# A change to a kernel

A Trainium2 kernel in raw Bass. Each change is traced through the code before it is run; then its result is given, and at the end why.

## The inputs

From the reference program:

~~~python
D_MODEL = 1024
BATCH = 1
SEQ = 256
DEPTH = 1
CHUNK = 64
MEM_LEN = 256
CONV_DIM = D_MODEL
CONV_WIDTH = 3
SB_HEADS = 16
SB_HEAD_DIM = 64
SB_DIM = SB_HEADS * SB_HEAD_DIM
SB_BLOCK = 128
X_HEADS = 4
X_HEAD_DIM = 256
X_DIM = X_HEADS * X_HEAD_DIM
N_BRANCH = 3
D_FF = 4 * D_MODEL
EPS = 1e-6
IN_SPLITS = [CONV_DIM, CONV_DIM, CONV_DIM, SB_DIM, SB_DIM, SB_DIM, X_DIM, N_BRANCH * D_MODEL]
IN_COLS = int(sum(IN_SPLITS))
DEPTH_2 = 2
FOX_HEADS = 8
FOX_HEAD_DIM = 64
FOX_WIDTH = FOX_HEADS * FOX_HEAD_DIM
RET_HEADS = 4
RET_HEAD_DIM = 128
RET_WIDTH = RET_HEADS * RET_HEAD_DIM
MIX_WIDTH = FOX_WIDTH + RET_WIDTH
IN_COLS_2 = 3 * FOX_WIDTH + FOX_HEADS + 4 * RET_WIDTH
D_FF_2 = 4 * D_MODEL
Q_BLOCK = 128
RET_CHUNK = 128
ROPE_BASE = 10000.0
LN_EPS = 1e-5
GN_EPS = 1e-5
DEEPNORM_ALPHA = (2 * DEPTH_2) ** 0.25
DEEPNORM_BETA = (8 * DEPTH_2) ** -0.25
_drawn_inputs = setup_inputs
def setup_inputs(seed=0):
    out = dict(first_inputs(seed))
    for name, value in second_inputs(seed + 1).items():
        if name != "x":
            out[name + "_2"] = value
    return out
def setup_inputs(seed=0):
    import zlib
    import numpy as np
    out = dict(_drawn_inputs(seed))
    spreads = {}
    factors = {'g_mix': 2.689,
     'g_mem': 8.0,
     'q_norm_g': 8.0,
     'k_norm_g': 8.0,
     'g_mlp': 3.034,
     'ret_gn_g_2': 8.0}
    for name, (base, spread) in spreads.items():
        noise = np.random.default_rng([zlib.crc32(name.encode()), seed]).standard_normal(out[name].shape)
        drawn = base * np.exp(spread * noise) if base else spread * noise
        out[name] = __import__('jax').numpy.asarray(drawn.astype(out[name].dtype))
    for name, factor in factors.items():
        out[name] = (out[name] * factor).astype(out[name].dtype)
    return out
~~~

## The kernel

This version passes the check below. Parts that the changes do not touch are left out, as marked.

~~~python
import numpy as np
import concourse.bass as bass
from concourse import mybir
from contextlib import ExitStack
F32 = mybir.dt.float32
F32R = mybir.dt.float32r
ALU = mybir.AluOpType
ACT = mybir.ActivationFunctionType
AX = mybir.AxisListType
P = 128
D = 1024
T = 256
KT = D // P
# ... lines 14 to 19 left out
GATED = {"sb": 36, "x": 44, "conv": 52}
WO1 = 60
# ... lines 22 to 37 left out
class Steps:
    def __init__(self, eng, sem, base=0):
        self.eng, self.sem, self.base, self.n = eng, sem, base, 0
    def mark(self, ins):
        ins.then_inc(self.sem, 1)
        self.n += 1
    def settle(self):
        self.eng.wait_ge(self.sem, self.base + self.n)
def build(nc, mem_t, x_t, x, w1, w2, wf, rows1, rows2, par1, par2, con1, con2, out):
    with ExitStack() as ctx:
        def sb(name, shape, dt=F32):
# ... lines 49 to 51 left out
        raw = sb("raw", [P, 2, HALF])
        w_hi = sb("w_hi", [P, 4, HALF], F32R)
        w_lo = sb("w_lo", [P, 4, HALF], F32R)
        H_hi, H_lo = sb("H_hi", [P, KT, T], F32R), sb("H_lo", [P, KT, T], F32R)
        R_hi, R_lo = sb("R_hi", [P, KT, T], F32R), sb("R_lo", [P, KT, T], F32R)
        Q_hi, Q_lo = sb("Q_hi", [P, KT, T], F32R), sb("Q_lo", [P, KT, T], F32R)
        B1, B2, B3 = (sb(f"B{i}", [P, KT, T]) for i in (1, 2, 3))
        B4 = sb("B4", [P, KT, T + 2])
        B5, B6, B7 = (sb(f"B{i}", [P, KT, T]) for i in (5, 6, 7))
        spb = sb("spb", [P, 2, 2, 384])
        soft = sb("soft", [P, 2, 384])
        staged = sb("staged", [P, 2, 512])
        sqh = sb("sqh", [P, 2, 512])
        rs = sb("rs", [P, 3, T])
        cst = sb("cst", [P, CONSTS1])
        par = sb("par", [P, PARAMS1])
        lpar = sb("lpar", [P, PARAMS2])
        small = sb("small", [P, 4, 16])
        fgate = sb("fgate", [P, 2, 16])
        ident, gt = cst[:, C_ID:C_ID + P], cst[:, C_GT:C_GT + P]
        le_one = cst[:, C_LE:C_LE + 2 * P]
        le, ones = cst[:, C_LE:C_LE + P], cst[:, C_ONE:C_ONE + P]
        past = cst[:, C_PAST:C_PAST + P]
        one_col = cst[:, C_ONE:C_ONE + 1]
        qs, ks = B1, B2
        vs = B3[:, :, :].rearrange("p a t -> p (a t)").rearrange("p (m n) -> p m n", m=2)
# ... lines 78 to 90 stand in the diff
        stats = rs[:, 0, 0:64].rearrange("p (m n) -> p m n", m=2)
        hid_s = spb[:, :, :, :].rearrange("p a b t -> p (a b t)")[:, 0:1024].rearrange(
            "p (a n) -> p a n", a=2)
        fq, fk = B1[:, 0:4, :], B1[:, 4:8, :]
        b3 = B3[:, :, :].rearrange("p a t -> p (a t)")
        fv = b3[:, 0:1024].rearrange("p (m n) -> p m n", m=2)
        rv = b3[:, 1024:2048].rearrange("p (m n) -> p m n", m=2)
        b4 = B4[:, :, :].rearrange("p a t -> p (a t)")
        inner = b4[:, 0:1536].rearrange("p (h n) -> p h n", h=4)
        rott = b4[:, 1536:2048].rearrange("p (h n) -> p h n", h=2)
        rq, rk = B5[:, 0:4, :], B5[:, 4:8, :]
        rg, ro = B6[:, 0:4, :], B6[:, 4:8, :]
        gsq, gr0 = B1[:, 0:4, :], B1[:, 4:8, :]
# ... lines 104 to 114 left out
        fpt = spb[:, 1, :, :]
        gps = ctx.enter_context(nc.psum_tensor("gps", [P, 4, 512], F32))
        aps = ctx.enter_context(nc.psum_tensor("aps", [P, 4, 512], F32))
        raw_loaded = [sem("raw_loaded0"), sem("raw_loaded1")]
        names = """in_loaded0 in_loaded1 mem_loaded x_loaded par_loaded con_loaded lpar_loaded out_stored
            hi_ready lo_ready gemm_done evac act_step dve_step pads
            nsq nsum nvar nlog nrow nt nhi nlo resid acc_ready sqsum rows_loaded
            t_sq t_var t_log t_z t_tr
            up_tr
            staged_free conv_y cv_hi cv_lo
# ... lines 125 to 131 stand in the diff
        block = ctx.enter_context(nc.Block())
        def acc(m, cp):
            return aps[:, 2 * m + cp, :]
        def wo_acc(m, cp):
            return gps[:, ((1, 2), (3, 0))[m][cp], :]
        def chunk(buf, m, j):
            return buf[:, m, 512 * j:512 * (j + 1)]
        def turned(m, j):
            return aps[:, 2 * m + j, :]
        def operand(buf, m, j):
            return buf[:, 4 * j:4 * j + 4, m * P:(m + 1) * P]
        def four(ap):
            return ap.rearrange("p (a t) -> p a t", a=4)
# ... lines 145 to 157 left out
        def _(sp):
            def load(h0, l, src, first=False, n=HALF):
                if not first:
                    sp.wait_ge(s["lo_ready"], h0 + (l - 1))
                sp.dma_start(raw[:, raw_slot(l), 0:n], src).then_inc(raw_loaded[raw_slot(l)], 16)
            for a in range(2):
                sp.dma_start(B6[:, 4 * a:4 * a + 4, :],
                             x_t[a * D // 2:(a + 1) * D // 2].rearrange("(k p) t -> p k t", p=P))\
# ... lines 166 to 168 left out
            load(0, 0, w1[0], first=True)
            load(0, 1, w1[1], first=True)
# ... lines 171 to 173 left out
            with sp.Fori(0, 17) as i:
                for a in range(2):
                    sp.wait_ge(s["lo_ready"], i * 2 + a + 3)
# ... lines 177 to 179 left out
            def load_main(first, last):
                with sp.Fori(first, last) as i:
                    for a in range(2):
                        sp.wait_ge(s["lo_ready"], i * 2 + a + 37)
# ... lines 184 to 186 left out
            sp.dma_start(g_mlp, rows1[0:1, :].to_broadcast([P, D])).then_inc(s["rows_loaded"], 16)
# ... lines 188 to 191 left out
            for ly in range(LAYERS):
                h0 = ly * HALVES2 + HALVES1
                def load_pair(i):
                    for a in range(2):
                        if i == 1:
                            load(h0, LF + a, wf[ly, a], n=32)
                        else:
                            sp.wait_ge(s["lo_ready"], h0 + 2 * i + a - 1)
# ... lines 200 to 218 left out
                with sp.Fori(13, HALVES2 // 2) as i:
                    for a in range(2):
                        sp.wait_ge(s["lo_ready"], i * 2 + (h0 + a - 1))
# ... lines 222 to 233 left out
        def _(act):
            st = Steps(act, s["act_step"])
            def split(h0, l, n=HALF, start=False):
                act.wait_ge(raw_loaded[raw_slot(l)], raw_count(h0, l))
                if not start:
                    act.wait_ge(s["gemm_done"], h0 + (l - 3))
                act.activation(w_hi[:, ring(l), 0:n], raw[:, raw_slot(l), 0:n], ACT.Copy)\
                   .then_inc(s["hi_ready"], 1)
# ... lines 242 to 244 left out
            def bank(l, ringsize=3):
                return gps[:, l % ringsize, :]
            def two(ap):
                return ap.rearrange("p (a t) -> p a t", a=2)
            def evac(dst, src, done, scale=1.0):
                act.wait_ge(s["gemm_done"], done)
                act.activation(dst, src, ACT.Copy, scale=scale).then_inc(s["evac"], 1)
# ... lines 252 to 289 left out
            def up(h, l, uu, par_, a, fresh=False):
                act.wait_ge(s["gemm_done"], h + (l + 1))
                if not fresh:
                    act.wait_ge(s["ffn_sq"], uu - 1)
                act.activation(staged[:, a, :], up_bank(par_, a), ACT.Relu)\
                   .then_inc(s["ffn_relu"], 1)
                act.wait_ge(s["ffn_relu"], uu + 1)
                t0 = 4 * par_ + 2 * a
                act.activation(Q_hi[:, t0:t0 + 2, :], two(staged[:, a, :]), ACT.Square)\
                   .then_inc(s["ffn_hi"], 1)
            def up_relu(h0, l0, ub, m):
                act.wait_ge(s["gemm_done"], h0 + (l0 + m + 1))
                if ub:
                    act.wait_ge(s["ffn_sq"], ub + m - 1)
                act.activation(staged[:, m, :], up_bank(0, m), ACT.Relu).then_inc(s["ffn_relu"], 1)
            def up_hi(n, ub, m):
                act.wait_ge(s["up_tr"], 2 * n + m + 1)
                act.activation(Q_hi[:, 0:4, m * P:(m + 1) * P], four(up_bank(0, m)), ACT.Copy)\
                   .then_inc(s["ffn_hi"], 1)
# ... lines 309 to 336 left out
            def sb_out(i):
                act.wait_ge(s["sb_o"], i + 1)
                act.activation(Q_hi[:, i, :], gps[:, 3, 0:T], ACT.Copy).then_inc(s["sb_ohi"], 1)
# ... lines 340 to 353 left out
            def head_squares(n):
                i = n % 4
                act.wait_ge(s["evac"], (MK + n if n < 4 else XQ + n - 4) + 1)
# ... lines 357 to 363 left out
            def cx_out(h):
                act.wait_ge(s["cx_o"], h + 1)
                act.activation(ox[:, 2 * h:2 * h + 2, :], two(aps[:, 2, :]), ACT.Copy)\
                   .then_inc(s["cx_oe"], 1)
            def cx_copy(h):
# ... lines 369 to 371 left out
                act.activation(xpt, aps[:, 3, :], ACT.Copy).then_inc(s["cx_pt"], 1)
# ... lines 373 to 385 left out
            rms_norm(0, B1, H_hi)
            for l in range(1, 4):
                split(0, l, start=True)
            staged_n = 0
            for h in range(FFN1):
                ps = bank(h)
                if h < SK:
                    i = h - SQ
                    evac(qs[:, 2 * i:2 * i + 2, :], two(ps), h + 1, scale=0.125)
                elif h < SV:
                    i = h - SK
                    evac(ks[:, 2 * i:2 * i + 2, :], two(ps), h + 1)
                elif h < CC:
                    if (h - SV) % 2:
                        for m in range(2):
                            evac(chunk(vs, m, (h - SV) // 2), bank(h - 1 + m), h + 1)
                elif h < CH:
                    i = h - CC
                    evac(u[:, 2 * i:2 * i + 2, 2:T + 2], two(ps), h + 1)
                elif h < MK:
                    if staged_n >= 2:
                        act.wait_ge(s["staged_free"], staged_n - 1)
                    evac(staged[:, staged_n % 2, :], ps, h + 1)
                    staged_n += 1
                elif h < MV or XQ <= h < XQ + 4:
                    i = h - (MK if h < MV else XQ)
                    evac((kx if h < MV else qx)[:, 2 * i:2 * i + 2, :], two(ps), h + 1)
                elif h < XQ:
                    if (h - MV) % 2:
# ... lines 415 to 435 stand in the diff
                        squares(B7, B5, 2 * a, 2 * a + 2, s["nsq"])
                if h == MEM0 + 2:
                    rms_norm(1, B4, R_hi)
                if SB0 <= h <= SB0 + 18 and h % 2 == 0:
                    t = (h - SB0) // 2
                    if t >= 2:
                        sb_out(t - 2)
                    if t < SB_PAIRS:
                        sb_softplus(t)
                    if 1 <= t <= SB_PAIRS:
# ... lines 446 to 452 left out
                if XQ <= h < XQ + 4:
                    i = h - XQ
                    act.wait_ge(s["gemm_done"], XQ)
                    act.wait_ge(s["conv_y"], i + 1)
                    act.activation(R_hi[:, 2 * i:2 * i + 2, :], y[:, 2 * i:2 * i + 2, :], ACT.Copy)\
# ... lines 458 to 467 left out
                if h == GATED["x"] - 1:
                    act.wait_ge(s["gemm_done"], h + 1)
                    for i in range(4):
                        act.activation(Q_hi[:, 2 * i:2 * i + 2, :], ox[:, 2 * i:2 * i + 2, :], ACT.Copy)\
                           .then_inc(s["ox_hi"], 1)
            mlp_norm()
            act.wait_ge(s["staged_free"], staged_n)
            ffn(0, FFN1, 0)
            for m in range(2):
                turn_hi(N_END, m, H_hi)
            split_gates(HALVES1, 0)
            for ly in range(LAYERS):
                h0 = ly * HALVES2 + HALVES1
                e0 = ly * EVACS2 + EVACS1
                def fox_softplus():
                    act.wait_ge(s["f_logit"], ly + 1)
                    fa = small[:, 0, :]
                    st.mark(act.activation(fa, fgate[:, 0, :], ACT.Abs))
                    st.settle()
                    st.mark(act.activation(fa, fa, ACT.Exp, scale=-1.0))
                    st.settle()
                    act.activation(fa, fa, ACT.Ln, bias=one_col).then_inc(s["f_sp"], 1)
                def fox_out(c):
                    act.wait_ge(s["fx_o"], ly * 8 + (2 * c + 2))
                    act.activation(Q_hi[:, c, :], aps[:, 3, 0:T], ACT.Copy).then_inc(s["fx_ohi"], 1)
                def fox_copy(h):
                    act.wait_ge(s["fx_t"], ly * 8 + (h + 1))
                    act.activation(fpt[:, h % 2, :], aps[:, 2, 0:384], ACT.Copy).then_inc(s["fx_pt"], 1)
# ... lines 496 to 503 left out
                for l in range(LWO):
                    ps = bank(l)
# ... lines 506 to 509 left out
                    elif l == LF + 1:
                        act.wait_ge(s["gemm_done"], done)
                        act.activation(gate_rows, gps[0:FOX_HEADS, LF % 3, 0:T], ACT.Copy)\
                           .then_inc(s["evac"], 1)
# ... lines 514 to 530 left out
                    if l == LFQ:
                        act.wait_ge(s["f_cols"], ly + 1)
                        act.activation(fgate[:, 0, :], gps[:, 3, 0:16], ACT.Copy).then_inc(s["f_gate"], 1)
# ... lines 534 to 542 left out
                    if l == LRG + 1:
# ... lines 544 to 548 left out
                        act.wait_ge(s["evac"], e0 + evac_count(l))
                        act.activation(rsig, rg, ACT.Sigmoid).then_inc(s["rg_sig"], 1)
# ... lines 551 to 559 left out
                        for b in range(2):
                            act.wait_ge(s["gn_y"], ly * 2 + (b + 1))
                            act.activation(Q_hi[:, 4 + 2 * b:6 + 2 * b, :], ro[:, 2 * b:2 * b + 2, :],
                                           ACT.Copy).then_inc(s["gn_hi"], 1)
# ... lines 564 to 571 left out
        def _(dve):
            st = Steps(dve, s["dve_step"])
            def split(h0, l, n=HALF):
                dve.wait_ge(s["hi_ready"], h0 + (l + 1))
                dve.tensor_tensor(w_lo[:, ring(l), 0:n], raw[:, raw_slot(l), 0:n],
                                  w_hi[:, ring(l), 0:n].bitcast(F32), ALU.subtract)\
                   .then_inc(s["lo_ready"], 1)
            def two(ap):
                return ap.rearrange("p (a t) -> p a t", a=2)
            def rsqrt(ps, scale, eps, v, r0, a, r, ready, log, count, done, between=None):
                dve.tensor_scalar(v, ps, scale, eps, ALU.mult, ALU.add).then_inc(ready, 1)
# ... lines 583 to 648 left out
            def sum_done(n, m, j, last):
                if m == 0:
                    dve.wait_ge(s["acc_ready"], 2 * n + j + 1)
                else:
                    dve.wait_ge(s["gemm_done"], last - 1 + j)
            def mlp_norm(last):
# ... lines 655 to 657 left out
                def rooted(m):
                    dve.wait_ge(s["t_sq"], 2 * m + 2)
                    st.settle()
                    dve.tensor_scalar(stats[:, m, 14:15], stats[:, m, 20:21], stats[:, m, 21:22],
                                      EPS_RMS, ALU.add, ALU.add).then_inc(s["t_var"], 1)
# ... lines 663 to 677 left out
            def layer_norm(n, out, hi, lo, last):
# ... lines 679 to 690 left out
                def finished(m, j):
                    t = chunk(X, m, j)
                    dve.scalar_tensor_tensor(t, t, stats[:, m, 17:18], b_row[:, 512 * j:512 * (j + 1)],
                                             ALU.mult, ALU.add).then_inc(s["t_z"], 1)
# ... lines 695 to 718 left out
            def up(uu, par_, a):
                t0 = 4 * par_ + 2 * a
                dve.wait_ge(s["ffn_relu"], uu + 1)
                dve.tensor_tensor(hid_s[:, a, :], staged[:, a, :], staged[:, a, :], ALU.mult)\
                   .then_inc(s["ffn_sq"], 1)
                dve.wait_ge(s["ffn_sq"], uu + 1)
                dve.wait_ge(s["ffn_hi"], uu + 1)
                dve.tensor_tensor(Q_lo[:, t0:t0 + 2, :], two(hid_s[:, a, :]),
                                  Q_hi[:, t0:t0 + 2, :].bitcast(F32), ALU.subtract)\
                   .then_inc(s["hidden"], 1)
            def up_square(ub, m):
                dve.wait_ge(s["ffn_relu"], ub + m + 1)
                dve.tensor_tensor(hid_s[:, m, :], staged[:, m, :], staged[:, m, :], ALU.mult)\
                   .then_inc(s["ffn_sq"], 1)
            def up_lo(ub, m):
                dve.wait_ge(s["ffn_hi"], ub + m + 1)
                t = Q_lo[:, 0:4, m * P:(m + 1) * P]
                dve.tensor_tensor(t, four(up_bank(0, m)),
                                  Q_hi[:, 0:4, m * P:(m + 1) * P].bitcast(F32), ALU.subtract)\
                   .then_inc(s["hidden"], 1)
# ... lines 739 to 772 left out
            def sb_out(i):
                dve.wait_ge(s["sb_ohi"], i + 1)
                dve.tensor_tensor(Q_lo[:, i, :], gps[:, 3, 0:T], Q_hi[:, i, :].bitcast(F32),
                                  ALU.subtract).then_inc(s["sb_olo"], 1)
            def sb_parts(i):
# ... lines 778 to 784 left out
                dve.scalar_tensor_tensor(b, z, 0.0, b, ALU.min, ALU.subtract).then_inc(s["sb_lb"], 1)
            def sb_arg(i):
# ... lines 787 to 789 left out
                dve.tensor_tensor(b, b, aps[:, 2:4, 0:384], ALU.subtract).then_inc(s["sb_arg"], 1)
# ... lines 791 to 793 left out
            def head_norm(n):
# ... lines 795 to 803 left out
                for j in range(2):
                    t = dst[:, 2 * i + j, :]
                    ins = dve.scalar_tensor_tensor(t, t, par[:, g + j:g + j + 1], rs[:, 2, :],
                                                   ALU.mult, ALU.mult)
                ins.then_inc(s["hn_norm"], 1)
            def cx_max(h):
                dve.wait_ge(s["cx_s"], h + 1)
                st.mark(dve.tensor_reduce(small[:, 0, 2 * h:2 * h + 2], two(aps[:, h % 2, :]),
                                          AX.X, ALU.max))
                st.settle()
                dve.tensor_scalar(small[:, 1, 2 * h:2 * h + 2], small[:, 0, 2 * h:2 * h + 2],
                                  -1.0 / 16, None, ALU.mult).then_inc(s["cx_max"], 1)
            def cx_scale(h):
                dve.wait_ge(s["cx_exp"], 2 * h + 2)
                st.mark(dve.reciprocal(small[:, 3, 2 * h:2 * h + 2], small[:, 2, 2 * h:2 * h + 2]))
                st.settle()
                for t in range(2):
                    ins = dve.tensor_scalar(xp[:, t, :], xp[:, t, :],
                                            small[:, 3, 2 * h + t:2 * h + t + 1], None, ALU.mult)
# ... lines 823 to 825 left out
            rms_norm(0, B6, B1, H_hi, H_lo, par[:, G_MIX:G_MIX + KT], between=lambda: split(0, 0))
            for l in range(1, 4):
                split(0, l)
            staged_n = 0
            for h in range(FFN1):
# ... lines 831 to 840 left out
                if CH <= h < MK:
                    dve.wait_ge(s["evac"], h + 1)
                    i = (h - CH) % 4
                    sg = two(staged[:, staged_n % 2, :])
                    staged_n += 1
                    if h < CB:
                        t = u[:, 2 * i:2 * i + 2, 2:T + 2]
                        dve.wait_ge(s["pads"], 1)
                        dve.tensor_tensor(t, t, sg, ALU.mult).then_inc(s["staged_free"], 1)
                        dve.wait_ge(s["staged_free"], staged_n)
                        for tap in (2, 1, 0):
                            for k in (2 * i, 2 * i + 1):
                                wc = par[:, CONVW + 8 * tap + k:CONVW + 8 * tap + k + 1]
                                if tap == 2:
                                    ins = dve.tensor_scalar(y[:, k, :], u[:, k, 2:T + 2], wc, None, ALU.mult)
                                else:
                                    ins = dve.scalar_tensor_tensor(y[:, k, :], u[:, k, tap:T + tap], wc,
                                                                   y[:, k, :], ALU.mult, ALU.add)
                            st.mark(ins)
                            st.settle()
# ... lines 861 to 884 stand in the diff
                if h == MEM0 + 2:
                    rms_norm(1, B7, B4, R_hi, R_lo, par[:, G_MEM:G_MEM + KT])
                    dve.wait_ge(s["nlo"], 8)
                    dve.memset(u[:, :, 0:2], 0.0).then_inc(s["pads"], 1)
                if HN0 <= h < HN0 + 8:
                    head_norm(h - HN0)
                if XQ <= h < XQ + 4:
                    i = h - XQ
                    if i == 0:
                        dve.wait_ge(s["staged_free"], 8)
                        dve.sem_inc(s["conv_y"], 4)
                    dve.wait_ge(s["cv_hi"], i + 1)
                    dve.tensor_tensor(R_lo[:, 2 * i:2 * i + 2, :], y[:, 2 * i:2 * i + 2, :],
                                      R_hi[:, 2 * i:2 * i + 2, :].bitcast(F32), ALU.subtract)\
# ... lines 899 to 903 left out
                if h == GATED["x"] - 1:
                    for i in range(4):
                        dve.wait_ge(s["ox_hi"], i + 1)
                        dve.tensor_tensor(Q_lo[:, 2 * i:2 * i + 2, :], ox[:, 2 * i:2 * i + 2, :],
                                          Q_hi[:, 2 * i:2 * i + 2, :].bitcast(F32), ALU.subtract)\
                           .then_inc(s["ox_lo"], 1)
# ... lines 910 to 914 left out
            for m in range(2):
# ... lines 916 to 918 left out
                turn_lo(N_END, m, H_hi, H_lo)
# ... lines 920 to 922 left out
            for ly in range(LAYERS):
# ... lines 924 to 927 left out
                def forget(h):
# ... lines 929 to 931 left out
                    dve.tensor_scalar(m[:, 0:256], le_one, logf[:, h:h + 1], None, ALU.mult)
                    dve.tensor_scalar(m[:, 256:384], le, logf[:, 8 + h:9 + h], None, ALU.mult)\
                       .then_inc(s["f_m"], 1)
                def fox_max(h):
# ... lines 936 to 939 left out
                    dve.tensor_tensor(lg, aps[:, h % 2, 0:384], causal, ALU.add).then_inc(s["fx_l"], 1)
# ... lines 941 to 945 left out
                    dve.tensor_scalar(small[:, 1, 2 * h:2 * h + 2], small[:, 3, 2 * h:2 * h + 2],
                                      -1.0, None, ALU.mult).then_inc(s["fx_max"], 1)
                def fox_scale(h):
# ... lines 949 to 954 left out
                    dve.tensor_scalar(lg[:, 128:384], lg[:, 128:384], small[:, 3, 2 * h + 1:2 * h + 2],
                                      None, ALU.mult).then_inc(s["fx_p"], 1)
                def fox_out(c):
                    dve.wait_ge(s["fx_ohi"], ly * 4 + (c + 1))
                    dve.tensor_tensor(Q_lo[:, c, :], aps[:, 3, 0:T], Q_hi[:, c, :].bitcast(F32),
                                      ALU.subtract).then_inc(s["fx_oe"], 1)
                def rotate(r):
# ... lines 962 to 966 left out
                    dve.tensor_tensor(x, x, rott, ALU.add).then_inc(s["rt_x"], 1)
                for l in range(LWO):
                    if l == LFQ:
# ... lines 970 to 972 left out
                        dve.tensor_tensor(fg, fg, lpar[:, B_F:B_F + 8].unsqueeze(1).to_broadcast([P, 2, 8]),
                                          ALU.add).then_inc(s["f_logit"], 1)
# ... lines 975 to 990 left out
                    if l in (LRG - 1, LRG):
                        for h in ((0,) if l < LRG else (1, 2, 3)):
# ... lines 993 to 995 left out
                            dve.tensor_tensor(inner[:, h, 256:384], sc[:, 256:384], decay[:, h, 0:128],
                                              ALU.mult).then_inc(s["rn_m"], 1)
                    if l <= LRG:
                        split(h0, l + 4)
                    if l == LRG + 1:
                        def centre(b):
                            t = ro[:, 2 * b:2 * b + 2, :]
                            dve.wait_ge(s["gn_mean"], ly * 2 + (b + 1))
                            dve.scalar_tensor_tensor(t, two(aps[:, 2 + b, :]), -1.0 / P, t, ALU.mult,
                                                     ALU.add).then_inc(s["gn_c"], 1)
# ... lines 1006 to 1024 left out
                        def gn_lo(b):
                            dve.wait_ge(s["gn_hi"], ly * 2 + (b + 1))
                            dve.tensor_tensor(Q_lo[:, 4 + 2 * b:6 + 2 * b, :], pair(ro, b),
                                              Q_hi[:, 4 + 2 * b:6 + 2 * b, :].bitcast(F32),
                                              ALU.subtract).then_inc(s["gn_lo"], 1)
                        for b in range(2):
                            dve.wait_ge(s["gn_var"], ly * 2 + (b + 1))
                            dve.tensor_scalar(pair(gv, b), two(aps[:, b, :]), 1.0 / P, EPS_GN,
                                              ALU.mult, ALU.add).then_inc(s["gn_v"], 1)
# ... lines 1034 to 1054 left out
        def _(pe):
# ... lines 1056 to 1075 left out
            def rows_first(h0, l, bank_, op_hi, op_lo, split_count=None):
                pe.wait_ge(s["lo_ready"], h0 + (l + 1))
                if split_count is not None:
                    ins = rows_part(l, bank_, op_hi, op_lo, range(2), range(KT), split_count)
                else:
                    for nt in range(2):
                        ins = rows_part(l, bank_, op_hi, op_lo, (nt,), range(KT))
                ins.then_inc(s["gemm_done"], 1)
            def tokens_part(l, out, m, g, op_hi, op_lo, start=False, stop=False, ks=range(4),
                            hi_ready=None, lo_ready=None):
                r = ring(l)
                rows = slice(m * P, (m + 1) * P)
                if hi_ready is not None:
                    pe.wait_ge(*hi_ready)
# ... lines 1090 to 1094 left out
                if lo_ready is not None:
                    pe.wait_ge(*lo_ready)
# ... lines 1097 to 1101 left out
            def tokens_half(h0, l, g, banks, op_hi, op_lo, second_free=None):
                pe.wait_ge(s["lo_ready"], h0 + (l + 1))
                tokens_part(l, gps[:, banks[0], :], 0, g, op_hi, op_lo, start=(g == 0), stop=(g == 1))
                if second_free is not None:
                    pe.wait_ge(s["evac"], second_free)
                tokens_part(l, gps[:, banks[1], :], 1, g, op_hi, op_lo, start=(g == 0), stop=(g == 1))\
                    .then_inc(s["gemm_done"], 1)
            def turn(n, m, src, ready, count):
                for j in range(2):
                    pe.wait_ge(ready, count + 2 * m + j + 1)
                    for k in range(4):
# ... lines 1113 to 1118 stand in the diff
                    for g in range(2):
                        pe.wait_ge(s["lo_ready"], h0 + (l + g + 1))
                        c = 4 * (n + 2) + 2 * m + g + 1
                        ins = tokens_part(l + g, banks[m], m, g, op_hi, op_lo, start=(g == 0),
                                          stop=(g == 1), hi_ready=(s["nhi"], c), lo_ready=(s["nlo"], c))
                        if m == 1:
                            ins.then_inc(s["gemm_done"], 1)
            def sum_tiles(src, tiles, out, start, stop):
                for k in tiles:
                    ins = pe.matmul(out, ones, src[:, k, 0:T], start=(start and k == tiles[0]),
                                    stop=(stop and k == tiles[-1]))
                return ins
            def ffn(h0, l0, n, src, ready, count):
                ub = 16 * n
                def up(h, l, par_, free_count):
                    for a in range(2):
                        pe.wait_ge(s["ffn_relu"], free_count + a)
                        rows_first(h, l + a, (2 * par_ + a + 1) % 4, R_hi, R_lo)
                def down(h, l, par_, uu, first=False):
                    pe.wait_ge(s["hidden"], uu)
                    for a in range(2):
                        pe.wait_ge(s["lo_ready"], h + (l + a + 1))
                        for m in range(2):
                            ins = tokens_part(l + a, acc(m, a), m, par_, Q_hi, Q_lo, start=first)
                        ins.then_inc(s["gemm_done"], 1)
                def last_down(l, par_, uu):
                    pe.wait_ge(s["hidden"], uu)
                    for m in range(2):
                        for a in range(2):
                            pe.wait_ge(s["lo_ready"], h0 + (l + a + 1))
                            ins = tokens_part(l + a, acc(m, a), m, par_, Q_hi, Q_lo, stop=True)
                            ins.then_inc(s["acc_ready" if m == 0 else "gemm_done"], 1)
                i = n if n == 0 else 2 * n
                tokens_after_norm(h0, l0, i, [up_bank(0, 0), up_bank(0, 1)], R_hi, R_lo, src, ready, count)
                rows_first(h0, l0 + 2, 3, R_hi, R_lo)
                for m in range(2):
                    pe.wait_ge(s["ffn_sq"], ub + m + 1)
                    for k in range(4):
                        ins = pe.transpose(up_bank(0, m)[:, k * P:(k + 1) * P],
                                           hid_s[:, m, k * P:(k + 1) * P], ident)
                    ins.then_inc(s["up_tr"], 1)
                rows_first(h0, l0 + 3, 0, R_hi, R_lo)
                down(h0, l0 + 4, 0, ub + 2, first=True)
# ... lines 1162 to 1218 left out
            def cx_transpose(h):
# ... lines 1220 to 1222 left out
                for m in range(2):
                    for t in range(2):
                        ins = pe.transpose(aps[:, 3, m * T + t * P:m * T + (t + 1) * P],
                                           xp[:, t, m * P:(m + 1) * P], ident)
# ... lines 1227 to 1240 left out
            for h in range(FFN1):
                if 3 <= h < WO1:
                    pe.wait_ge(s["evac"], h - 2)
                if h < SV:
                    rows_first(0, h, h % 3, H_hi, H_lo, (s["nhi"], s["nlo"], 0, (1, 2, 3, 4)) if h == 0 else None)
                elif h < CC:
                    g = (h - SV) % 2
                    tokens_half(0, h, g, ((h - g) % 3, (h - g + 1) % 3), H_hi, H_lo, h - 1 if g == 0 else None)
                elif h < MK or XQ <= h < XQ + 4:
                    rows_first(0, h, h % 3, H_hi, H_lo)
                elif h < MV:
                    rows_first(0, h, h % 3, R_hi, R_lo, (s["nhi"], s["nlo"], 4, (1, 2, 3, 4)) if h == MK else None)
                elif h < XQ:
# ... lines 1254 to 1283 stand in the diff
                    pe.wait_ge(s["sqsum"], 2)
                    sum_tiles(B5, (0, 1), aps[:, 3, 0:T], True, True).then_inc(s["nsum"], 1)
                if SB0 <= h <= SB0 + 18 and h % 2 == 0:
                    t = (h - SB0) // 2
                    if t == 2:
                        pe.wait_ge(s["evac"], CC)
                    if t >= 2:
                        sb_values(t - 2)
                    if t < SB_PAIRS:
                        if t == 0:
                            pe.wait_ge(s["evac"], SV)
# ... lines 1295 to 1307 left out
            pe.wait_ge(s["evac"], EVACS1)
            ffn(0, FFN1, 0, scaled, s["t_z"], 0)
            pe.wait_ge(s["con_loaded"], 16)
            for ly in range(LAYERS):
# ... lines 1312 to 1329 left out
                def fox_transpose(h):
# ... lines 1331 to 1333 left out
                    for c in range(3):
                        ins = pe.transpose(aps[:, 2, c * P:(c + 1) * P],
                                           fl[:, h % 2, c * P:(c + 1) * P], ident)
# ... lines 1337 to 1347 left out
                def rotate(r):
# ... lines 1349 to 1351 left out
                    pe.wait_ge(s["evac"], e0 + (LRQ + r))
# ... lines 1353 to 1372 left out
                def w_out():
                    def half_ready(l):
                        pe.wait_ge(s["lo_ready"], h0 + (l + 1))
                    def free(l):
                        pe.wait_ge(s["evac"], e0 + evac_count(l))
                    half_ready(LWO)
                    free(LRV + 1)
                    tokens_part(LWO, wo_acc(0, 0), 0, 0, Q_hi, Q_lo, start=True, ks=range(3),
                                hi_ready=(s["fx_oe"], ly * 4 + 3))
                    tokens_part(LWO, wo_acc(0, 0), 0, 0, Q_hi, Q_lo, ks=range(3, 4),
                                hi_ready=(s["fx_oe"], ly * 4 + 4))
                    retention_mean(0)
                    retention_mean(1)
                    tokens_part(LWO, wo_acc(1, 0), 1, 0, Q_hi, Q_lo, start=True)\
                        .then_inc(s["gemm_done"], 1)
# ... lines 1388 to 1393 left out
                    tokens_part(LWO + 1, wo_acc(1, 1), 1, 0, Q_hi, Q_lo, start=True)\
                        .then_inc(s["gemm_done"], 1)
                    for b, ks in enumerate((range(0, 2), range(2, 4))):
                        for a in range(2):
                            half_ready(LWO + 2 + a)
                            ins = tokens_part(LWO + 2 + a, wo_acc(0, a), 0, 1, Q_hi, Q_lo, stop=(b == 1), ks=ks,
                                              hi_ready=(s["gn_hi"], ly * 2 + b + 1),
                                              lo_ready=(s["gn_lo"], ly * 2 + b + 1))
                            if b == 1:
                                ins.then_inc(s["acc_ready"], 1)
                    for a in range(2):
                        tokens_part(LWO + 2 + a, wo_acc(1, a), 1, 1, Q_hi, Q_lo, stop=True)\
                            .then_inc(s["gemm_done"], 1)
                pe.wait_ge(s["ffn_relu"], ly * 16 + 16)
                for l in range(LWO):
                    if l == LFQ:
                        pe.wait_ge(s["evac"], e0 + 2)
                    elif l > LFQ and l != LRV + 1:
                        pe.wait_ge(s["evac"], e0 + evac_count(l - 3))
# ... lines 1413 to 1420 left out
                    elif LF <= l < LFQ:
                        pe.wait_ge(s["lo_ready"], h0 + (l + 1))
# ... lines 1423 to 1430 left out
                        ins.then_inc(s["gemm_done"], 1)
# ... lines 1432 to 1437 left out
                    if l == LFQ:
                        pe.wait_ge(s["evac"], e0 + 3)
# ... lines 1440 to 1447 left out
                    if 6 <= l < 14:
                        if l == 6:
                            pe.wait_ge(s["evac"], e0 + LFK)
# ... lines 1451 to 1464 left out
                    if l == LRG + 1:
                        pe.wait_ge(s["evac"], e0 + evac_count(LRV + 1))
                        retention_values(0)
                        retention_values(1)
                w_out()
# ... lines 1470 to 1496 left out
def kernel(**inputs):
# ... lines 1498 to 1500 left out
    def halves(w):
        j = w.shape[1] // 256
        return w.reshape(KT, P, j, 256).transpose(2, 1, 0, 3).reshape(j, P, HALF)
    def deep_halves(w):
        j = w.shape[0] // 512
        return w.reshape(j, 4, P, w.shape[1] // 512, 512).transpose(0, 3, 2, 1, 4).reshape(-1, P, HALF)
    def value_halves(w):
        return np.concatenate([deep_halves(w[:, c:c + 512]) for c in range(0, w.shape[1], 512)])
    def mlp_order(up, down):
        u, d = halves(up), deep_halves(down)
        parts = [value_halves(up[:, 0:512]), u[2:4], d[0:2]]
        for j in range(2, 8):
# ... lines 1513 to 1527 stand in the diff
        w = a["w_in_2"][ly]
        fq, fk = halves(w[:, 0:512]), halves(w[:, 512:1024])
        w2.append(np.concatenate(
            [value_halves(w[:, 1024:1536]), fq[0:1], fk[0:1], fq[1:2], fk[1:2], halves(w[:, 1544:2568]),
             value_halves(w[:, 2568:3080]), halves(w[:, 3080:3592]), deep_halves(a["w_out_2"][ly])]
            + mlp_order(a["w_ff1_2"][ly], a["w_ff2_2"][ly])))
        wf.append(w[:, 1536:1544].reshape(2, 4, P, 8).transpose(0, 2, 1, 3).reshape(2, P, 32))
    w2 = np.concatenate(w2)
    def cols(v):
        return v.reshape(-1, P).T
# ... lines 1538 to 1551 left out
    out = nc.dram_tensor("out", (T, D), F32, kind="ExternalOutput").ap()
    build(nc, *args, out)
    r = run(nc, [arrays], core_ids=[0])
    return np.ascontiguousarray(r.results[0]["out"]).reshape(1, T, D)
~~~

## The check

Each version is built for the chip and then run in the instruction-level simulator with its race detector on. The run must end, and the outputs must be finite and agree with the reference within bounds. A version can fail by a data race, a semaphore race, a deadlock, NaN or inf, wrong values, a read of memory that it has not written, or a refusal by the build. The simulator fills memory that was never written with NaN and refuses most reads of bytes that still belong to an earlier tile.

## Change 1, to the kernel above

~~~diff
--- before.py
+++ after.py
@@ -78,13 +78,13 @@
         u, y = B4, B5
         kx, qx = B6, B7
         vx = B4[:, :, :].rearrange("p a t -> p (a t)")[:, 0:2 * D].rearrange("p (m n) -> p m n", m=2)
-        merged, ox = B1, B3
+        ox = B3
         b5 = B5[:, :, :].rearrange("p a t -> p (a t)")
         xp, xpt = b5[:, 0:512].rearrange("p (m n) -> p m n", m=2), b5[:, 512:1024]
         gate = b5[:, 1024:2048].rearrange("p (m n) -> p m n", m=2)
         X = B2[:, :, :].rearrange("p a t -> p (a t)").rearrange("p (m n) -> p m n", m=2)
         g_mlp = B6[:, 0:4, :].rearrange("p a t -> p (a t)")
-        scaled = B1[:, :, :].rearrange("p a t -> p (a t)").rearrange("p (m n) -> p m n", m=2)
+        merged = scaled = B1[:, :, :].rearrange("p a t -> p (a t)").rearrange("p (m n) -> p m n", m=2)
         dump = b5[:, 0:1024].rearrange("p (a n) -> p a n", a=2)
         ln_rows = [B[:, :, :].rearrange("p a t -> p (a t)").rearrange("p (r n) -> p r n", r=2)
                    for B in (B3, B1)]
@@ -125,7 +125,7 @@
             sb_z sb_sp sb_soft sb_lb sb_t sb_arg sb_e sb_a sb_o sb_ohi sb_olo
             hsq hn_sum hn_var hn_log hn_row hn_norm
             cx_s cx_max cx_exp cx_p cx_t cx_pt cx_o cx_oe ox_hi ox_lo
-            mg mg_hi mg_lo ffn_relu ffn_sq ffn_hi hidden
+            mg mg_tr mg_hi mg_lo ffn_relu ffn_sq ffn_hi hidden
             f_cols f_gate f_logit f_sp f_m fx_s fx_l fx_max fx_e fx_p fx_t fx_pt fx_o fx_ohi fx_oe
             rt_mm rt_x rg_sig rn_s rn_m rn_o rn_oe gn_mean gn_c gn_sq gn_var gn_v gn_log gn_y gn_hi gn_lo""".split()
         s = {n: sem(n) for n in names}
@@ -415,21 +415,24 @@
                         for m in range(2):
                             evac(chunk(vx, m, (h - MV) // 2), bank(h - 1 + m), h + 1)
                 elif h < WO1:
-                    if (h - 36) % 2 == 0:
-                        act.wait_ge(s["gemm_done"], h + 1)
-                        act.wait_ge(s["staged_free"], staged_n - 1)
-                        act.activation(gate[:, staged_n % 2, :], ps, ACT.Sigmoid).then_inc(s["evac"], 1)
-                    else:
-                        act.wait_ge(s["staged_free"], staged_n - 1)
-                        evac(staged[:, staged_n % 2, :], ps, h + 1)
-                        staged_n += 1
-                        if h > GATED["conv"]:
-                            i = (h - GATED["conv"]) // 2
-                            act.wait_ge(s["mg"], i + 1)
-                            act.activation(Q_hi[:, 2 * i:2 * i + 2, :], merged[:, 2 * i:2 * i + 2, :],
-                                           ACT.Copy).then_inc(s["mg_hi"], 1)
+                    if (h - 36) % 4 == 1:
+                        for m in range(2):
+                            act.wait_ge(s["gemm_done"], h + 1)
+                            act.wait_ge(s["staged_free"], staged_n + m - 1)
+                            act.activation(gate[:, m, :], bank(h - 1 + m), ACT.Sigmoid).then_inc(s["evac"], 1)
+                    elif (h - 36) % 4 == 3:
+                        for m in range(2):
+                            act.wait_ge(s["staged_free"], staged_n - 1)
+                            evac(staged[:, m, :], bank(h - 1 + m), h + 1)
+                            staged_n += 1
                 elif h == WO1:
                     act.preload_act_table_set("natural_log_exp_and_others")
+                if h in (GATED["conv"] + 4, WO1):
+                    for m in range(2):
+                        j = int(h == WO1)
+                        act.wait_ge(s["mg_tr"], 2 * j + m + 1)
+                        act.activation(operand(Q_hi, m, j), four(turned(m, j)), ACT.Copy)\
+                           .then_inc(s["mg_hi"], 1)
                 if h == MEM0:
                     act.wait_ge(s["mem_loaded"], 16)
                     for a in range(2):
@@ -861,24 +864,27 @@
                     else:
                         t = y[:, 2 * i:2 * i + 2, :]
                         dve.tensor_tensor(t, t, sg, ALU.mult).then_inc(s["staged_free"], 1)
-                elif 36 <= h < WO1 and (h - 36) % 2 == 1:
-                    i = (h - 36) // 2 % 4
-                    dve.wait_ge(s["evac"], h + 1)
-                    m = merged[:, 2 * i:2 * i + 2, :]
-                    sg, gg = staged[:, staged_n % 2, :], gate[:, staged_n % 2, :]
-                    staged_n += 1
-                    if h < GATED["x"]:
-                        dve.tensor_tensor(m, two(sg), two(gg), ALU.mult).then_inc(s["staged_free"], 1)
-                    else:
-                        st.mark(dve.tensor_tensor(sg, sg, gg, ALU.mult))
-                        st.settle()
-                        dve.tensor_tensor(m, m, two(sg), ALU.add).then_inc(s["staged_free"], 1)
-                    if h > GATED["conv"]:
-                        dve.wait_ge(s["staged_free"], staged_n)
-                        dve.sem_inc(s["mg"], 1)
-                        dve.wait_ge(s["mg_hi"], i + 1)
-                        dve.tensor_tensor(Q_lo[:, 2 * i:2 * i + 2, :], m,
-                                          Q_hi[:, 2 * i:2 * i + 2, :].bitcast(F32), ALU.subtract)\
+                elif 36 <= h < WO1 and (h - 36) % 4 == 3:
+                    for m in range(2):
+                        dve.wait_ge(s["evac"], h + m)
+                        t = chunk(merged, m, (h - 36) // 4 % 2)
+                        sg, gg = staged[:, m, :], gate[:, m, :]
+                        staged_n += 1
+                        if h < GATED["x"]:
+                            dve.tensor_tensor(t, sg, gg, ALU.mult).then_inc(s["staged_free"], 1)
+                        else:
+                            st.mark(dve.tensor_tensor(sg, sg, gg, ALU.mult))
+                            st.settle()
+                            dve.tensor_tensor(t, t, sg, ALU.add).then_inc(s["staged_free"], 1)
+                            if h > GATED["conv"]:
+                                dve.wait_ge(s["staged_free"], staged_n)
+                                dve.sem_inc(s["mg"], 1)
+                if h in (GATED["conv"] + 4, WO1):
+                    for m in range(2):
+                        j = int(h == WO1)
+                        dve.wait_ge(s["mg_hi"], 2 * j + m + 1)
+                        dve.tensor_tensor(operand(Q_lo, m, j), four(turned(m, j)),
+                                          operand(Q_hi, m, j).bitcast(F32), ALU.subtract)\
                            .then_inc(s["mg_lo"], 1)
                 if h == MEM0:
                     square_sums(4)
@@ -1113,6 +1119,13 @@
                         ins = pe.transpose(turned(m, j)[:, k * P:(k + 1) * P],
                                            chunk(src, m, j)[:, k * P:(k + 1) * P], ident)
                     ins.then_inc(s["t_tr"], 1)
+            def turn_merged(j):
+                for m in range(2):
+                    pe.wait_ge(s["mg"], 2 * j + m + 1)
+                    for k in range(4):
+                        ins = pe.transpose(turned(m, j)[:, k * P:(k + 1) * P],
+                                           chunk(merged, m, j)[:, k * P:(k + 1) * P], ident)
+                    ins.then_inc(s["mg_tr"], 1)
             def tokens_after_norm(h0, l, n, banks, op_hi, op_lo, src, ready, count):
                 for m in range(2):
                     turn(n, m, src, ready, count)
@@ -1254,30 +1267,39 @@
                     g = (h - MV) % 2
                     tokens_half(0, h, g, ((h - g) % 3, (h - g + 1) % 3), R_hi, R_lo, h - 1 if g == 0 else None)
                 elif h < WO1:
-                    if (h - 36) % 2 == 0:
-                        rows_first(0, h, h % 3, H_hi, H_lo)
-                    elif h < GATED["x"]:
-                        if h == GATED["sb"] + 1:
+                    g, first = (h - 36) % 2, GATED["conv"] + 2
+                    banks = ((h - g) % 3, (h - g + 1) % 3)
+                    second_free = h - 1 if g == 0 else None
+                    if (h - 36) % 4 < 2:
+                        tokens_half(0, h, g, banks, H_hi, H_lo, second_free)
+                    elif h < GATED["conv"]:
+                        if h == GATED["sb"] + 2:
                             pe.wait_ge(s["sb_olo"], SB_PAIRS)
-                        rows_first(0, h, h % 3, Q_hi, Q_lo)
-                    elif h < GATED["conv"]:
-                        rows_first(0, h, h % 3, Q_hi, Q_lo, (s["ox_hi"], s["ox_lo"], 0, (1, 2, 3, 4)) if h == GATED["x"] + 1 else None)
+                        if h == GATED["x"] + 2:
+                            pe.wait_ge(s["ox_lo"], 2)
+                        if h == GATED["x"] + 3:
+                            pe.wait_ge(s["ox_lo"], 4)
+                        tokens_half(0, h, g, banks, Q_hi, Q_lo, second_free)
                     else:
-                        if h == GATED["conv"] + 1:
+                        if h == first:
                             pe.wait_ge(s["cv_lo"], 4)
-                        rows_first(0, h, h % 3, R_hi, R_lo)
+                        tokens_half(0, h, g, banks, R_hi, R_lo, second_free)
+                    if h == GATED["conv"] + 4:
+                        turn_merged(0)
                 elif h < WO1 + 2:
                     pe.wait_ge(s["lo_ready"], h + 1)
                     for m in range(2):
                         ins = tokens_part(h, acc(m, h - WO1), m, 0, Q_hi, Q_lo, start=True,
-                                          hi_ready=(s["mg_hi"], 2), lo_ready=(s["mg_lo"], 2))
+                                          hi_ready=(s["mg_hi"], m + 1), lo_ready=(s["mg_lo"], m + 1))
                     ins.then_inc(s["gemm_done"], 1)
+                    if h == WO1:
+                        turn_merged(1)
                 elif h == WO1 + 2:
                     for m in range(2):
                         for a in range(2):
                             pe.wait_ge(s["lo_ready"], h + a + 1)
                             ins = tokens_part(h + a, acc(m, a), m, 1, Q_hi, Q_lo, stop=True,
-                                              hi_ready=(s["mg_hi"], 4), lo_ready=(s["mg_lo"], 4))
+                                              hi_ready=(s["mg_hi"], m + 3), lo_ready=(s["mg_lo"], m + 3))
                             ins.then_inc(s["acc_ready" if m == 0 else "gemm_done"], 1)
                 if h == MEM0 + 2:
                     pe.wait_ge(s["nrow"], 1)
@@ -1513,15 +1535,16 @@
             parts += [u[2 * j:2 * j + 2], d[2 * j - 2:2 * j]]
         return parts + [d[14:16]]
     def pairs(g, w):
-        return [x[i:i + 1] for i in range(4) for x in (g, w)]
+        return [value_halves(x[:, c:c + 512]) for c in (0, 512) for x in (g, w)]
     win, kv = a["w_in"][0], a["w_mem_kv"][0]
-    col = [halves(win[:, i * D:(i + 1) * D]) for i in range(10)]
-    c_h, c_b, c_c, sq, sk, sv, xq, g0, g1, g2 = col
+    col = [halves(win[:, i * D:(i + 1) * D]) for i in range(7)]
+    c_h, c_b, c_c, sq, sk, sv, xq = col
+    g0, g1, g2 = (win[:, i * D:(i + 1) * D] for i in (7, 8, 9))
     w1 = np.concatenate(
         [sq, sk, value_halves(win[:, 5 * D:6 * D]), c_c, c_h, c_b, halves(kv[:, :D]),
          value_halves(kv[:, D:]), xq]
-        + pairs(g1, halves(a["w_sb_out"][0])) + pairs(g2, halves(a["w_x_out"][0]))
-        + pairs(g0, halves(a["w_conv_out"][0])) + [deep_halves(a["w_out"][0])]
+        + pairs(g1, a["w_sb_out"][0]) + pairs(g2, a["w_x_out"][0])
+        + pairs(g0, a["w_conv_out"][0]) + [deep_halves(a["w_out"][0])]
         + mlp_order(a["w_up"][0], a["w_down"][0]))
     w2, wf = [], []
     for ly in range(LAYERS):
~~~

### Trace

1. The hunks, in order:
   - Views: `ox = B3` stands alone. `merged = scaled` becomes a [P, 2, 1024] token-row view of B1, where it was [P, KT, T].
   - Semaphores: `mg_tr` is added.
   - ACT: gates (halves with (h-36)%4 == 1) and values (== 3) leave gps in pairs. At h = 56 and h = 60, Q_hi is copied from `turned(m, j)`.
   - DVE: the merge works on `chunk(merged, m, j)` and increments `mg`. At 56 and 60, Q_lo is made from `turned(m, j)`.
   - PE helper: `turn_merged(j)` does four transposes into `turned(m, j)` and increments `mg_tr`.
   - PE loop: h = 36..59 uses `tokens_half`. `turn_merged(0)` comes at 56 and `turn_merged(1)` after the matmuls of 60. The waits on `mg_hi` and `mg_lo` change to m+1 and m+3.
   - Host: the weight order becomes two gate halves, two value halves, for columns 0 and 512.

2. Host order. `value_halves` of a 1024x512 slice gives two halves, k tiles 0-3 and 4-7. A branch is therefore gate, gate, value, value, twice: eight halves, as before. That agrees with (h-36)%4 and g = (h-36)%2. `(h - 36) // 4 % 2` gives j = 0 at 39, 47, 55 and j = 1 at 43, 51, 59. The layout is consistent.

3. gps rotation.
   - h = 36/37 use banks 0, 1; h = 38/39 use 2, 0; h = 40/41 use 1, 2.
   - At h = 38, PE waits `evac` >= 36 (bank 2 was last used by h = 35, whose evacuation makes 36). The second bank waits 37, which is the gate of bank 0.
   - At h = 40, `evac` >= 38 frees bank 1 and 39 frees bank 2.
   - At h = 56, banks 2, 0 wait 54 and 55; bank 0 held h = 54's first row block, whose evacuation makes 55.

   These counts hold.

4. Does the staged/gate handshake lock up? `staged_n` is 8 on entry.
   - ACT at 37 waits `staged_free` >= 7 and then 8; at 39, 7 and then 8.
   - DVE at 39 waits `evac` >= 39 and 40, then raises `staged_free` to 9 and 10.
   - ACT at 41 waits 9 and 10.
   - At 57, `staged_n` is 18, with waits 17 and 18 that DVE met at 55.

   Every slot is consumed before its reuse, and no cycle appears.

5. gate[1] is now written at h = 37 instead of 38, over y tiles 6, 7 of B5, which DVE reads for R_lo at h = 35. What orders the two may sit in the omitted split and head-norm lines (the value of HN0 among them). This stays undecided and carries no weight below.

6. ox operands. `ox_lo` >= 2 at h = 46 covers tiles 0-3, and >= 4 at h = 47 covers 4-7. For sb, `sb_olo` >= SB_PAIRS stands at h = 38, the first value half. For conv, `first` = 54 waits `cv_lo` >= 4. The operands are ready.

7. `mg` and `turn_merged(0)`. DVE at 55 runs, for m = 0, 1, multiply, settle, add, `wait_ge(staged_free)`, then `sem_inc(mg)`, so `mg` reaches 1 and 2. PE at 56 waits 1 and 2 and transposes `chunk(merged, m, 0)` into aps banks 0 and 2. Earlier uses of aps by the cross-attention are behind PE's `ox_lo` waits, since the ox copies follow its outputs. Q_hi and Q_lo were last read by PE at h = 51, which precedes the transposes that raise `mg_tr`. The fill of Q is ordered.

8. Now the output matmuls use the same banks. `acc(m, cp)` is `aps[:, 2 * m + cp, :]` and `turned(m, j)` is `aps[:, 2 * m + j, :]`, so acc(m, j) and turned(m, j) are the same bank.
   - At h = 60, acc(m, 0) is written to banks 0 and 2, the banks of turned(m, 0).
   - `hi_ready=(s["mg_hi"], m + 1)` holds the first products until ACT has read the bank.
   - `lo_ready=(s["mg_lo"], m + 1)` is waited only after the omitted first group of lines, which by position would be matmuls needing only the high operand.
   - DVE's read of the bank for Q_lo ends with `mg_lo`. Whether the `lo_ready` wait for half 60 closes this depends on where the omitted DVE split stands.

   This is a suspicion that the printed lines do not fully decide.

9. The second set of banks is plainer. PE order at h = 60: matmuls into banks 0 and 2, then `turn_merged(1)`.
   - That waits `mg` >= 3, transposes into turned(0, 1) = bank 1, and raises `mg_tr` to 3.
   - It waits `mg` >= 4, transposes into turned(1, 1) = bank 3, and raises `mg_tr` to 4.

   PE then goes to h = 61: `tokens_part(h, acc(m, h - WO1), ..., start=True, hi_ready=(s["mg_hi"], m + 1), lo_ready=(s["mg_lo"], m + 1))`. Here acc(0, 1) is bank 1 and acc(1, 1) is bank 3.

10. Which wait keeps those matmuls off the transposed data?
   - `mg_hi` >= 1, 2 and `mg_lo` >= 1, 2 were met by the j = 0 copies, and PE had already waited for them at 60.
   - The readers of turned(m, 1) raise `mg_hi` to 3, 4 and `mg_lo` to 3, 4. Those values are waited on only at h = 62.
   - The `evac` wait covers only h < 60.
   - `lo_ready` >= 62 means the split of half 61. Four halves are split before the loop, and ACT's split of l waits `gemm_done` >= l-3, which is the completion of half l-4. Half 61 can thus be split around trip 57, before the copies of trip 60.

   Nothing printed closes the question.

11. The overlap on a run. After `mg_tr` = 3, ACT begins `activation(operand(Q_hi, 0, 1), four(turned(0, 1)), ACT.Copy)` on bank 1, and DVE reads the same bank only after `mg_hi` = 3. Meanwhile PE does four transposes for m = 1 and starts its matmuls into bank 1 with `start=True`. DVE's subtract, and for bank 3 ACT's copy too, come at the same time or later. PE writes land in issue order, but that orders nothing against ACT or DVE. The Trainium skill's PSUM page says two engines on one bank and quadrant at once raise a collision and are not arbitrated. The overwritten columns would also spoil Q_hi and Q_lo for tiles 4-7.

12. Remaining places.
   - At h = 62, waits `m + 3` on both semaphores are right for the second k group.
   - `scaled` sharing B1 is written by the MLP norm only after the accumulations, hence after the transposes of merged.
   - The transposes are fp32 into fp32 PSUM, 128 by 128, with `ident` as in the other turns: legal.
   - `mg_tr` is in the names list.
   - No deadlock: `mg` = 4 needs only DVE at 59, whose `evac` counts 59 and 60 follow gemm 60.

13. Weighing. The fault of step 10 is met on every schedule as a missing order: PE's matmuls of half 61 write aps banks 1 and 3 while ACT and DVE still have to read turned(m, 1) from them. The possible race of step 8 on banks 0 and 2 is of the same class and comes slightly earlier. Wrong values would follow, but the race detector should report the unordered PSUM accesses first. The forecast is a data race.

Verdict before the run: it fails with a data race (chance of passing: 4 in 100).

### Result

The version failed with a data race.

~~~text
PsumBankConflict: PSUM bank conflict (core 0): Activation READ(aps) and the earlier PE WRITE(aps) both use PSUM bank 5, partitions 0-31, and nothing orders them: the earlier instruction is PE instruction #2320 and engine Activation is only synchronized with PE instructions through #2312.
Prior Instruction I-6006 :  PE Matmult out=[dt.float32@aps_set+512:[[2048, 128], [1, 512]]] in=[dt.float32r@w_lo_set+2560:[[8192, 128], [1, 512]], dt.float32r@Q_hi_set+256:[[2048, 128], [1, 128]]] start_tensor_calc=False stop_tensor_calc=False tile_size=(128, 128) tile_position=(0, 0) 
Current Instruction I-901 : ACT Activation wait:S[mg_tr]>=3 out=[dt.float32r@Q_hi_set+1024:[[2048, 128], [256, 4], [1, 128]]] in=[dt.float32@aps_set+512:[[2048, 128], [1, 512]], 0, 1, 0] func=ActivationFunctionType.Copy  update:S[mg_hi]++1
~~~

## Trying a fix

Steps 9 and 10 found this fault. Bank 5 is `turned(0, 1)` and also `acc(0, 1)`: PE's I-6006 belongs to half 61, and ACT's I-901 waits `mg_tr` >= 3. PE must await `mg_lo` 3 and 4; the same wait at half 60, for 1 and 2, settles step 8.

~~~diff
--- before.py
+++ after.py
@@ -1290,4 +1290,5 @@
                     pe.wait_ge(s["lo_ready"], h + 1)
                     for m in range(2):
+                        pe.wait_ge(s["mg_lo"], 2 * (h - WO1) + m + 1)
                         ins = tokens_part(h, acc(m, h - WO1), m, 0, Q_hi, Q_lo, start=True,
                                           hi_ready=(s["mg_hi"], m + 1), lo_ready=(s["mg_lo"], m + 1))
~~~

`mg_lo` rises after DVE's read of a bank, and DVE reads only after `mg_hi`, so the wait orders both readers before PE's first write there. The transposes for 3 and 4 precede half 61 on PE, and a split of half 64 needs only `gemm_done` 61, raised by half 60, so no cycle shows. The remaining risk is a hidden fault in left-out lines or after trip 61, such as the reuse of B1. Chance of passing: 88 in 100.

The patched version passed the check.

The pass confirms that the `mg_lo` wait orders both readers before half 61 writes their banks. It cures the fault and gives up only PE's entry to a bank that ACT or DVE has still to read. The half 60 wait was not tested alone, and the patched version was not run on a chip. A split of half 64 does not need "only `gemm_done` 61": it also waits `raw_loaded`. Its place in trip 60 rests on left-out lines.

## Why change 1 failed

The deciding rule is that two engines must not access one PSUM bank and quadrant unordered; it is in the message and in the Trainium skill's PSUM page. Before the change the operands of the output product were made from `merged` in SBUF, so making them read no PSUM bank. By that page a chip does not arbitrate: matmuls could overwrite the data or collide with its readers, so the results can be wrong on a chip too.

The trace in hindsight. Steps 9 to 11 decided it, with the right bank and the right pair. Step 10's phrase "Those values are waited on only at h = 62" holds for PE; DVE at h = 60 also waits `mg_hi` >= 3 and 4 through `2 * j + m + 1`. The conclusion stands. Steps 8 and 10 leaned on left-out split lines, and step 10's split at trip 57 is a guess. Step 8's suspicion, PE entering banks 0 and 2 on `mg_hi` while DVE still reads, was not reported and stays undecided by the printed lines; the patched version excludes it, since PE there first waits `mg_lo` >= m + 1. Step 5's doubt about gate[1] over y is settled for the simulator only: the patched version keeps that write and passes.

To carry over. When transposes and later accumulations share PSUM banks, check that the first matmul into each bank is ordered after every reader of that very fill, not only after the readers of an earlier fill.
